# A change to a kernel

A Trainium2 kernel in Tile for eight cores. Each change is traced through the code before it is run; then its result is given, and at the end why.

## The reference

~~~python
import math
import jax, jax.numpy as jnp
from jax import lax
import numpy as np
D_MODEL = 1024
BATCH = 1
SEQ = 2048
DEPTH = 1
N_ATTN_HEADS = 4
ATTN_HEAD_DIM = 64
ATTN_V_DIM = 2 * ATTN_HEAD_DIM
ATTN_WIDTH = N_ATTN_HEADS * ATTN_V_DIM
LRU_WIDTH = D_MODEL - ATTN_WIDTH
LRU_BLOCKS = 8
LRU_BLOCK_DIM = LRU_WIDTH // LRU_BLOCKS
LRU_CONV_WIDTH = 4
LRU_CONV_LEFT = 2
LRU_C = 8.0
N_DIRECTIONS = 2
IN_WIDTH = 3 * ATTN_WIDTH + 2 * LRU_WIDTH
D_FF = 2816
FFN_CONV_WIDTH = 3
FFN_CONV_LEFT = (FFN_CONV_WIDTH - 1) // 2
Q_BLOCK = 128
NORM_EPS = 1e-6
kernel_name = "hymba_diffattn_rglru_convglu_encoder"
def rms_norm(x, g):
    xf = x.astype(jnp.float32)
    y = xf * lax.rsqrt(jnp.mean(xf * xf, axis=-1, keepdims=True) + NORM_EPS)
    return (y * g.astype(jnp.float32)).astype(x.dtype)
def depthwise_conv(x, w, b, left):
    width = w.shape[0]
    s = x.shape[1]
    xp = jnp.pad(x, ((0, 0), (left, width - 1 - left), (0, 0)))
    out = b
    for tap in range(width):
        out = out + xp[:, tap:tap + s] * w[tap]
    return out
def diff_attention(q, k, v, lam, lambda_init, subln_g):
    b, s, _ = q.shape
    qh = q.reshape(b, s, N_ATTN_HEADS, 2, ATTN_HEAD_DIM)
    kh = k.reshape(b, s, N_ATTN_HEADS, 2, ATTN_HEAD_DIM)
    vh = v.reshape(b, s, N_ATTN_HEADS, ATTN_V_DIM).astype(jnp.float32)
    scale = ATTN_HEAD_DIM ** -0.5
    slopes = jnp.exp2(-8.0 * jnp.arange(1, N_ATTN_HEADS + 1, dtype=jnp.float32) / N_ATTN_HEADS)
    key_pos = jnp.arange(s)
    def block(start):
        qb = lax.dynamic_slice_in_dim(qh, start, Q_BLOCK, axis=1)
        sc = jnp.einsum('bqhcd,bkhcd->bhcqk', qb, kh).astype(jnp.float32) * scale
        dist = jnp.abs(start + jnp.arange(Q_BLOCK)[:, None] - key_pos[None, :]).astype(jnp.float32)
        sc = sc - slopes[:, None, None, None] * dist
        p = jax.nn.softmax(sc, axis=-1)
        w = p[:, :, 0] - lam * p[:, :, 1]
        return jnp.einsum('bhqk,bkhe->bqhe', w, vh)
    starts = jnp.arange(s // Q_BLOCK) * Q_BLOCK
    o = lax.map(block, starts)
    o = jnp.moveaxis(o, 0, 1).reshape(b, s, N_ATTN_HEADS, ATTN_V_DIM)
    o = rms_norm(o, subln_g) * (1.0 - lambda_init)
    return o.reshape(b, s, ATTN_WIDTH).astype(q.dtype)
def _linear_combine(c1, c2):
    a1, b1 = c1
    a2, b2 = c2
    return a1 * a2, a2 * b1 + b2
def rg_lru(xc, w_a, b_a, w_x, b_x, lru_lambda, reverse):
    b, s, c = xc.shape
    xb = xc.reshape(b, s, LRU_BLOCKS, LRU_BLOCK_DIM)
    r = jax.nn.sigmoid(jnp.einsum('bsni,nij->bsnj', xb, w_a.astype(jnp.float32)).reshape(b, s, c)
                       + b_a.astype(jnp.float32))
    i = jax.nn.sigmoid(jnp.einsum('bsni,nij->bsnj', xb, w_x.astype(jnp.float32)).reshape(b, s, c)
                       + b_x.astype(jnp.float32))
    log_a = -LRU_C * r * jax.nn.softplus(-lru_lambda.astype(jnp.float32))
    a = jnp.exp(log_a)
    u = jnp.sqrt(-jnp.expm1(2.0 * log_a)) * (i * xc)
    _, h = lax.associative_scan(_linear_combine, (a, u), axis=1, reverse=reverse)
    return h
def recurrent_group(xr, gr, conv_w, conv_b, w_a, b_a, w_x, b_x, lru_lambda):
    xc = depthwise_conv(xr, conv_w, conv_b, LRU_CONV_LEFT).astype(jnp.float32)
    y = (rg_lru(xc, w_a[0], b_a[0], w_x[0], b_x[0], lru_lambda[0], reverse=False)
         + rg_lru(xc, w_a[1], b_a[1], w_x[1], b_x[1], lru_lambda[1], reverse=True))
    return (jax.nn.gelu(gr.astype(jnp.float32)) * y).astype(xr.dtype)
def conv_glu_ffn(h, w_up, conv_w, conv_b, w_down):
    u = depthwise_conv(h @ w_up, conv_w, conv_b, FFN_CONV_LEFT)
    gate, val = jnp.split(u, 2, axis=-1)
    return (jax.nn.gelu(gate) * val) @ w_down
def setup_float32(seed: int = 0) -> dict:
    key = jax.random.key(0)
    ks = jax.random.split(key, 24)
    f32 = jnp.float32
    def nrm(k, shape, scale):
        return jax.random.normal(k, shape, f32) * scale
    a0 = jax.random.uniform(ks[12], (DEPTH, N_DIRECTIONS, LRU_WIDTH), f32, 0.9, 0.999)
    s0 = a0 ** (1.0 / LRU_C)
    lru_lambda = jnp.log(s0) - jnp.log1p(-s0)
    return {
        "x": jax.random.normal(ks[0], (BATCH, SEQ, D_MODEL), f32),
        "attn_norm_g": 1.0 + nrm(ks[1], (DEPTH, D_MODEL), 0.02),
        "w_in": nrm(ks[2], (DEPTH, D_MODEL, IN_WIDTH), D_MODEL ** -0.5),
        "lambda_q1": nrm(ks[3], (DEPTH, ATTN_HEAD_DIM), 0.1),
        "lambda_k1": nrm(ks[4], (DEPTH, ATTN_HEAD_DIM), 0.1),
        "lambda_q2": nrm(ks[5], (DEPTH, ATTN_HEAD_DIM), 0.1),
        "lambda_k2": nrm(ks[6], (DEPTH, ATTN_HEAD_DIM), 0.1),
        "subln_g": 1.0 + nrm(ks[7], (DEPTH, ATTN_V_DIM), 0.02),
        "lru_conv_w": nrm(ks[8], (DEPTH, LRU_CONV_WIDTH, LRU_WIDTH), LRU_CONV_WIDTH ** -0.5),
        "lru_conv_b": nrm(ks[9], (DEPTH, LRU_WIDTH), 0.02),
        "lru_w_a": nrm(ks[10], (DEPTH, N_DIRECTIONS, LRU_BLOCKS, LRU_BLOCK_DIM, LRU_BLOCK_DIM), LRU_BLOCK_DIM ** -0.5),
        "lru_b_a": nrm(ks[11], (DEPTH, N_DIRECTIONS, LRU_WIDTH), 0.1),
        "lru_w_x": nrm(ks[13], (DEPTH, N_DIRECTIONS, LRU_BLOCKS, LRU_BLOCK_DIM, LRU_BLOCK_DIM), LRU_BLOCK_DIM ** -0.5),
        "lru_b_x": nrm(ks[14], (DEPTH, N_DIRECTIONS, LRU_WIDTH), 0.1),
        "lru_lambda": lru_lambda,
        "w_out": nrm(ks[15], (DEPTH, D_MODEL, D_MODEL), D_MODEL ** -0.5),
        "ffn_norm_g": 1.0 + nrm(ks[16], (DEPTH, D_MODEL), 0.02),
        "w_up": nrm(ks[17], (DEPTH, D_MODEL, 2 * D_FF), D_MODEL ** -0.5),
        "ffn_conv_w": nrm(ks[18], (DEPTH, FFN_CONV_WIDTH, 2 * D_FF), FFN_CONV_WIDTH ** -0.5),
        "ffn_conv_b": nrm(ks[19], (DEPTH, 2 * D_FF), 0.02),
        "w_down": nrm(ks[20], (DEPTH, D_FF, D_MODEL), D_FF ** -0.5),
        "final_norm_g": 1.0 + nrm(ks[21], (D_MODEL,), 0.02),
    }
def reference_float32(x, attn_norm_g, w_in, lambda_q1, lambda_k1, lambda_q2, lambda_k2, subln_g,
              lru_conv_w, lru_conv_b, lru_w_a, lru_b_a, lru_w_x, lru_b_x, lru_lambda,
              w_out, ffn_norm_g, w_up, ffn_conv_w, ffn_conv_b, w_down, final_norm_g):
    for l in range(DEPTH):
        h = rms_norm(x, attn_norm_g[l])
        proj = h @ w_in[l]
        q, k, v, xr, gr = jnp.split(
            proj, [ATTN_WIDTH, 2 * ATTN_WIDTH, 3 * ATTN_WIDTH, 3 * ATTN_WIDTH + LRU_WIDTH], axis=-1)
        lambda_init = 0.8 - 0.6 * math.exp(-0.3 * l)
        lam = (jnp.exp(jnp.sum(lambda_q1[l].astype(jnp.float32) * lambda_k1[l].astype(jnp.float32)))
               - jnp.exp(jnp.sum(lambda_q2[l].astype(jnp.float32) * lambda_k2[l].astype(jnp.float32)))
               + lambda_init)
        attn_out = diff_attention(q, k, v, lam, lambda_init, subln_g[l])
        lru_out = recurrent_group(xr, gr, lru_conv_w[l], lru_conv_b[l], lru_w_a[l], lru_b_a[l],
                                  lru_w_x[l], lru_b_x[l], lru_lambda[l])
        x = x + jnp.concatenate([attn_out, lru_out], axis=-1) @ w_out[l]
        x = x + conv_glu_ffn(rms_norm(x, ffn_norm_g[l]), w_up[l], ffn_conv_w[l], ffn_conv_b[l], w_down[l])
    return rms_norm(x, final_norm_g)
_drawn_inputs = setup_float32
def setup_float32(seed=0):
    import zlib
    import numpy as np
    out = dict(_drawn_inputs(seed))
    spreads = {}
    factors = {'lambda_q1': 3.932,
     'lambda_k1': 2.854,
     'lambda_q2': 8.0,
     'subln_g': 5.196,
     'lru_b_a': 5.804,
     'lru_b_x': 4.545,
     'ffn_norm_g': 4.282,
     'ffn_conv_b': 4.373,
     'final_norm_g': 2.746}
    for name, (base, spread) in spreads.items():
        noise = np.random.default_rng([zlib.crc32(name.encode()), seed]).standard_normal(out[name].shape)
        drawn = base * np.exp(spread * noise) if base else spread * noise
        out[name] = __import__('jax').numpy.asarray(drawn.astype(out[name].dtype))
    for name, factor in factors.items():
        out[name] = (out[name] * factor).astype(out[name].dtype)
    return out
def setup_inputs():
    return {k: jnp.asarray(v).astype(jnp.bfloat16) for k, v in setup_float32(0).items()}
def reference(**inputs):
    out = reference_float32(**{k: v.astype(jnp.float32) for k, v in inputs.items()})
    return jax.tree.map(lambda v: v.astype(jnp.bfloat16), out)
~~~

## The kernel

This version passes the check below.

~~~python
import numpy as np
import ml_dtypes
import concourse.bass as bass
import concourse.tile as tile
from concourse import mybir
BF = mybir.dt.bfloat16
F32 = mybir.dt.float32
AF = mybir.ActivationFunctionType
ALU = mybir.AluOpType
AX = mybir.AxisListType
GROUPS = [list(range(8))]
EPS = 1e-6
D = 1024
S = 2048
DFF = 2816
KB = 1024
def input_shard_spec():
    ch = ("core_a", "core_b", "hbm")
    return {
        "lru_conv_w": (None, None, ch),
        "lru_conv_b": (None, ch),
        "lru_w_a": (None, None, ch, None, None),
        "lru_b_a": (None, None, ch),
        "lru_w_x": (None, None, ch, None, None),
        "lru_b_x": (None, None, ch),
        "lru_lambda": (None, None, ch),
    }
def _tables():
    bf = ml_dtypes.bfloat16
    t = np.arange(S)
    hi, lo = (t // 128) * 128.0, (t % 128) * 1.0
    one, zero = np.ones(S), np.zeros(S)
    aug = np.zeros((8, 3, 5, S), np.float32)
    corr = np.zeros((8, 128, 128), np.float32)
    sc = np.zeros((8, 4), np.float32)
    j = np.arange(128)[:, None]
    i = np.arange(128)[None, :]
    for r in range(8):
        c = 8.0 * 2.0 ** (-2 * (r // 2 + 1))
        aug[r, 0] = np.stack([-c * hi, -c * lo, one, one, zero])
        aug[r, 1] = -aug[r, 0]
        aug[r, 1, 2:4] = -1.0
        aug[r, 2] = np.stack([one, one, c * hi, c * lo, one])
        corr[r] = -2.0 * c * np.maximum(j - i, 0)
        sc[r] = [1.0 - r % 2, -(r % 2), 0.0 if r == 0 else 1.0, 0.0 if r == 7 else 1.0]
    return aug.astype(bf), corr.astype(bf), sc
def kernel(tc, ins, outs):
    nc = tc.nc
    with tc.tile_pool(name="sb", bufs=1) as sb, tc.tile_pool(
        name="ps", bufs=1, space=bass.MemoryType.PSUM
    ) as ps:
        ET = mybir.EngineType
        with tc.manual_schedule(engines={ET.PE, ET.Activation, ET.DVE, ET.Pool, ET.SP}):
            _body(tc, nc, ins, outs, sb, ps)
def _body(tc, nc, ins, outs, sb, ps):
    pe, act, dve, pool, sp = nc.tensor, nc.scalar, nc.vector, nc.gpsimd, nc.sync
    cnt = [0]
    def T(shape, dt, off, name):
        cnt[0] += 1
        n = f"{name}_{cnt[0]}"
        return sb.tile(shape, dt, offset=off, name=n, tag=n)
    def P(shape, bank, name, dt=F32):
        cnt[0] += 1
        n = f"{name}_{cnt[0]}"
        return ps.tile(shape, dt, offset=bank * 2048, name=n, tag=n)
    cur = [0]
    def C(shape, dt, name):
        size = int(np.prod(shape[1:])) * (2 if dt == BF else 4)
        size = (size + 31) // 32 * 32
        t = T(shape, dt, cur[0], name)
        cur[0] += size
        return t
    pid = nc.partition_id()
    aug_np, corr_np, sc_np = _tables()
    id_d = nc.inline_tensor(np.eye(128).astype(ml_dtypes.bfloat16), name="id_tab")
    aug_d = nc.inline_tensor(aug_np, name="aug_tab")
    sc_d = nc.inline_tensor(sc_np, name="sc_tab")
    ct_d = nc.inline_tensor(corr_np, name="corr_tab")
    halo_d = nc.dram_tensor("halo_rows", [8, 2, D], BF)
    ident_t = C([128, 128], BF, "ident")
    corr_t = C([128, 128], BF, "corr")
    ident, corr = ident_t[:], corr_t[:]
    ident2t = C([128, 64], BF, "ident2t")
    eps = C([128, 2], F32, "eps")
    sct = C([128, 4], F32, "sct")
    gatt = C([128, 8], BF, "gatt")
    gatt32 = C([128, 8], F32, "gatt32")
    gffn = C([128, 8], BF, "gffn")
    gffn32 = C([128, 8], F32, "gffn32")
    gsub = C([128, 1], BF, "gsub")
    gsub32 = C([128, 1], F32, "gsub32")
    gfin = C([128, D], BF, "gfin")
    cwr = C([44, 4, 128], BF, "cwr")
    cw32 = C([128, 4, 44], F32, "cw32")
    lpar = C([128, 8], BF, "lpar")
    lpar32 = C([128, 8], F32, "lpar32")
    kk = C([128, 6], F32, "kk")
    wga = C([128, 2, 64], BF, "wga")
    wgx = C([128, 2, 64], BF, "wgx")
    dg = C([128, 4, 128], BF, "dg")
    lq = C([128, 4, 64], BF, "lq")
    lp = C([128, 2, 64], F32, "lp")
    ls = C([128, 4], F32, "ls")
    fac = C([128, 1], F32, "fac")
    ssq = C([128, 4], F32, "ssq")
    mhalf = C([128, 4], F32, "mhalf")
    rs = C([128, 16], F32, "rs")
    rso = C([128, 8], F32, "rso")
    fss = C([128, 8], F32, "fss")
    hcol = C([128, 8, 2], BF, "hcol")
    O_WOUT = 9 * KB
    assert cur[0] <= O_WOUT, cur[0]
    O_WUP = O_WOUT + 16 * KB
    O_WDN = O_WUP + 88 * KB
    O_R = O_WDN + 44 * KB
    cur[0] = O_R
    rQ = C([128, 8, 512], BF, "rQ")
    QR = C([128, 8, 256], BF, "QR")
    V = C([128, 16, 129], BF, "V")
    O_PT = cur[0]
    cur[0] += 6 * KB
    oS = [C([128, 8, 128], BF, "oS") for _ in range(2)]
    cS = [C([128, 8, 128], BF, "cS") for _ in range(2)]
    yr = C([128, 4, 256], BF, "yr")
    O_YSD = cur[0]
    ysd = C([64, 8, 256], BF, "ysd")
    xm = C([128, 2, D], BF, "xm")
    O_X2 = cur[0]
    x2 = C([128, 2, D], F32, "x2")
    O_TMP = cur[0]
    rX = T([64, 8, 512], BF, O_X2, "rX")
    win = T([128, 8, 2560], BF, O_WUP, "win")
    o = O_WUP + 44 * KB
    hT = T([128, 8, 256], BF, o, "hT")
    xs = T([128, 2, D], BF, o + 4 * KB, "xs")
    junk = T([128, 2, D], BF, o + 8 * KB, "junk")
    sV = T([128, 8, 2, 129], BF, o + 12 * KB, "sV")
    o = O_WUP + 66 * KB
    sX = T([64, 8, 512], BF, o, "sX")
    sQ = T([64, 8, 512], BF, o + 8 * KB, "sQ")
    x = ins["x"]
    w_in = ins["w_in"]
    for d in range(2):
        hs = slice(64 * d, 64 * d + 64)
        act.dma_start(out=lpar[hs, 7:8], in_=ins["lru_lambda"][:, d, :].rearrange("o c -> c o"))
    sp.dma_start(out=ident, in_=id_d[:, :])
    for t in range(2):
        sp.dma_start(out=xm[:, t, :], in_=x[0, bass.ds(pid * 256 + t * 128, 128), :])
    sp.dma_start(out=gatt[:], in_=ins["attn_norm_g"][0, :].rearrange("(k p) -> p k", p=128))
    def load_win(c0, n):
        sp.dma_start(
            out=win[:, :, c0 : c0 + n], in_=w_in[0, :, c0 : c0 + n].rearrange("(k p) c -> p k c", p=128)
        )
    for c0 in (1536, 2048, 1792, 2304):
        load_win(c0, 256)
    for c0 in (0, 512, 256, 768):
        load_win(c0, 256)
    load_win(1024, 256)
    load_win(1280, 256)
    pool.dma_start(out=corr, in_=ct_d[bass.ds(pid, 1), :, :].rearrange("o p f -> p (o f)"))
    pool.dma_start(out=sct[:], in_=sc_d[bass.ds(pid, 1), :].to_broadcast([128, 4]))
    warm = T([128, 512], BF, O_PT, "warm")
    dve.memset(warm[:], 0.0)
    dve.memset(eps[:, 0:1], EPS)
    dve.memset(mhalf[:], -0.5)
    dve.memset(sV[:, :, :, 128:129], 1.0)
    xr = T([128, S + 3], BF, O_WDN, "xr")
    for t_ in (wga, wgx, dg):
        dve.memset(t_[64:128], 0.0)
    pw = P([128, 512], 7, "pwarm")
    def warmup(n):
        for _ in range(n):
            pe.matmul(pw[:], warm[:, 0:128], warm[:], start=True, stop=True)
    warmup(16)
    dve.tensor_copy(kk[:, 0:1], lpar[:, 7:8])
    act.activation(kk[:, 1:2], kk[:, 0:1], AF.Abs)
    act.activation(kk[:, 1:2], kk[:, 1:2], AF.Exp, scale=-1.0)
    act.activation(kk[:, 1:2], kk[:, 1:2], AF.Ln, bias=1.0)
    def rstd(ap, n, width):
        pool.tensor_scalar(ap, ap, 1.0 / n, EPS, ALU.mult, ALU.add)
        pool.tensor_tensor(ap, ap, mhalf[:, 0:width], ALU.pow)
    act.activation(junk[:, 0, :], xm[:, 0, :], AF.Square, accum_out=ssq[:, 0:1])
    dve.tensor_tensor_reduce(
        junk[:, 1, :], xm[:, 1, :], xm[:, 1, :], 1.0, 0.0, ALU.mult, ALU.add, ssq[:, 1:2]
    )
    dve.tensor_copy(gatt32[:], gatt[:])
    rstd(ssq[:, 0:1], D, 1)
    rstd(ssq[:, 1:2], D, 1)
    pool.memset(rQ[64:128], 0.0)
    pool.memset(QR[64:128], 0.0)
    for t_, i in ((rQ[64:69, :, 0:256], 0), (QR[64:69, :, :], 1), (rQ[64:69, :, 256:512], 2)):
        pool.dma_start(
            out=t_, in_=aug_d[bass.ds(pid, 1), i, :, :].rearrange("o r (R t) -> (o r) R t", R=8)
        )
    for d in range(2):
        hs = slice(64 * d, 64 * d + 64)
        pool.dma_start(out=lpar[hs, 0:4], in_=ins["lru_conv_w"][0].rearrange("t c -> c t"))
        pool.dma_start(out=lpar[hs, 4:5], in_=ins["lru_conv_b"].rearrange("o c -> c o"))
        pool.dma_start(out=lpar[hs, 5:6], in_=ins["lru_b_a"][:, d, :].rearrange("o c -> c o"))
        pool.dma_start(out=lpar[hs, 6:7], in_=ins["lru_b_x"][:, d, :].rearrange("o c -> c o"))
    pool.dma_start(out=wga[0:64], in_=ins["lru_w_a"][0, :, 0].rearrange("d i j -> i d j"))
    pool.dma_start(out=wgx[0:64], in_=ins["lru_w_x"][0, :, 0].rearrange("d i j -> i d j"))
    for i, nm in enumerate(("lambda_q1", "lambda_k1", "lambda_q2", "lambda_k2")):
        pool.dma_start(out=lq[:, i, :], in_=ins[nm][:, :].to_broadcast([128, 64]))
    pool.memset(xr[64:128, :], 0.0)
    pool.memset(xr[0:64, 0:2], 0.0)
    pool.memset(xr[0:64, S + 2 : S + 3], 0.0)
    for t in range(2):
        dve.tensor_scalar(xs[:, t, :], xm[:, t, :], ssq[:, t : t + 1], None, ALU.mult)
    for t in range(2):
        tp = P([128, 8, 128], t, "tp", BF)
        for k in range(8):
            pe.transpose(tp[:, k, :], xs[:, t, k * 128 : (k + 1) * 128], ident)
        for k in range(8):
            dst, g = hT[:, k, t * 128 : (t + 1) * 128], gatt32[:, k : k + 1]
            if k % 2:
                act.activation(dst, tp[:, k, :], AF.Copy, scale=g)
            else:
                dve.tensor_scalar(dst, tp[:, k, :], g, None, ALU.mult)
    warmup(6)
    dve.tensor_scalar(kk[:, 2:3], kk[:, 0:1], -1.0, 0.0, ALU.mult, ALU.max)
    dve.tensor_tensor(kk[:, 3:4], kk[:, 1:2], kk[:, 2:3], ALU.add)
    dve.tensor_scalar(kk[:, 4:5], kk[:, 3:4], -4.0, None, ALU.mult)
    dve.tensor_scalar(kk[:, 5:6], kk[:, 3:4], 4.0, None, ALU.mult)
    kneg, kpos = kk[:, 4:5], kk[:, 5:6]
    nbk = [0]
    def proj(c0, name):
        nbk[0] += 1
        pg = P([128, 256], 4 + nbk[0] % 4, name)
        for k in range(8):
            pe.matmul(pg[:], win[:, k, c0 : c0 + 128], hT[:, k, :], start=k == 0, stop=k == 7)
        return pg
    def proj_qk(m):
        pg = proj(128 * m, "pq")
        for e in range(2):
            dve.tensor_copy(sQ[:, 2 * m + e, 0:256], pg[64 * e : 64 * e + 64, :])
        pg = proj(512 + 128 * m, "pk")
        for e in range(2):
            act.copy(sQ[:, 2 * m + e, 256:512], pg[64 * e : 64 * e + 64, :])
    def proj_v(t):
        nbk[0] += 1
        pv = P([128, 4, 128], 4 + nbk[0] % 4, "pv")
        for k in range(8):
            pe.matmul(
                pv[:], hT[:, k, t * 128 : (t + 1) * 128], win[:, k, 1024:1536], start=k == 0, stop=k == 7
            )
        for c in range(2):
            (act.copy if c else dve.tensor_copy)(sV[:, c::2, t, 0:128], pv[:])
    def alltoall(dst, src, pattern="R p S c -> S p R c", **kw):
        with tc.collective(replica_groups=GROUPS, shared_outs=[dst], sems=1) as cc:
            (recv,) = cc.sems
            cc.remote_dma_broadcast_einops(dst, src, remote_sem=recv, rearrange=pattern, **kw)
            cc.wait_inc(recv, 16, acquire=[dst])
    xcb = T([128, S], BF, O_WDN + 5 * KB, "xcb")
    th_r = T([128, S], F32, O_WDN + 9 * KB, "th_r")
    th_i = T([128, S], BF, O_WDN + 17 * KB, "th_i")
    aa = T([128, S], F32, O_WDN + 21 * KB, "aa")
    tau = T([128, S], BF, O_WDN + 29 * KB, "tau")
    uu = T([128, S], BF, O_WDN + 33 * KB, "uu")
    hh = T([128, S], BF, O_WDN + 9 * KB, "hh")
    def conv(c):
        px = P([128, 512], c % 2, "px")
        for t in range(4):
            pe.matmul(px[:], dg[:, t, :], xr[:, c * 512 + t : c * 512 + t + 512], start=t == 0, stop=t == 3)
        dve.tensor_scalar(xcb[:, c * 512 : c * 512 + 512], px[:], lpar32[:, 4:5], None, ALU.add)
    def gates(c):
        cs = slice(c * 512, (c + 1) * 512)
        for w, i, dst in ((wga, 5, th_r), (wgx, 6, th_i)):
            pr = P([128, 512], i - 3, "pr")
            pe.matmul(pr[:], w[:].rearrange("i d j -> i (d j)"), xcb[:, cs], start=True, stop=True)
            act.activation(dst[:, cs], pr[:], AF.Tanh, bias=lpar32[:, i : i + 1], scale=0.5)
        act.activation(aa[:, cs], th_r[:, cs], AF.Exp, bias=kneg, scale=kneg)
        act.activation(tau[:, cs], th_r[:, cs], AF.Tanh, bias=kpos, scale=kpos)
        dve.scalar_tensor_tensor(th_i[:, cs], th_i[:, cs], 1.0, xcb[:, cs], ALU.add, ALU.mult)
        dve.scalar_tensor_tensor(uu[:, cs], aa[:, cs], 0.25, aa[:, cs], ALU.mult, ALU.mult)
        dve.scalar_tensor_tensor(tau[:, cs], uu[:, cs], 0.25, tau[:, cs], ALU.add, ALU.mult)
    for m in range(4):
        pg = proj(1536 + 128 * m, "pxr")
        for e in range(2):
            dve.tensor_copy(sX[:, 2 * m + e, 0:256], pg[64 * e : 64 * e + 64, :])
        pg = proj(2048 + 128 * m, "pgr")
        for e in range(2):
            act.activation(sX[:, 2 * m + e, 256:512], pg[64 * e : 64 * e + 64, :], AF.Gelu_apprx_tanh)
        if m == 2:
            dve.tensor_copy(lpar32[:], lpar[:])
            dve.tensor_scalar(lpar32[:, 5:7], lpar32[:, 5:7], 0.5, None, ALU.mult)
            for h in range(2):
                hs = slice(64 * h, 64 * h + 64)
                dve.tensor_copy(ident2t[hs, :], ident[hs, hs])
                for t in range(4):
                    dve.tensor_scalar(
                        dg[0:64, t, hs], ident[0:64, 0:64], lpar32[0:64, t : t + 1], None, ALU.mult
                    )
    alltoall(rX[:], sX[:])
    proj_qk(0)
    proj_qk(1)
    dve.tensor_tensor(lp[:], lq[:, 0:4:2, :], lq[:, 1:4:2, :], ALU.mult)
    dve.tensor_reduce(ls[:, 0:2], lp[:], AX.X, ALU.add)
    dve.tensor_copy(xr[0:64, 2 : S + 2].rearrange("p (R t) -> p R t", R=8), rX[:, :, 0:256])
    proj_qk(2)
    conv(0)
    proj_qk(3)
    conv(1)
    alltoall(rQ[0:64], sQ[:])
    gates(0)
    proj_v(0)
    conv(2)
    gates(1)
    proj_v(1)
    Vr = V[:].rearrange("p (R t) v -> p R (t v)", R=8)
    alltoall(Vr, sV[:].rearrange("p S t v -> p S (t v)"))
    conv(3)
    act.activation(ls[:, 2:4], ls[:, 0:2], AF.Exp)
    dve.tensor_copy(QR[0:64, :, :], rQ[0:64, :, 0:256])
    gates(2)
    gates(3)
    dve.tensor_tensor(ls[:, 0:1], ls[:, 2:3], ls[:, 3:4], ALU.subtract)
    dve.tensor_scalar(ls[:, 1:2], ls[:, 0:1], 0.2, None, ALU.add)
    dve.scalar_tensor_tensor(fac[:], ls[:, 1:2], sct[:, 1:2], sct[:, 0:1], ALU.mult, ALU.add)
    sp.dma_start(out=gffn[:], in_=ins["ffn_norm_g"][0, :].rearrange("(k p) -> p k", p=128))
    sp.dma_start(out=gsub[:], in_=ins["subln_g"].rearrange("o p -> p o"))
    for t in range(3):
        sp.dma_start(out=cwr[:, t, :], in_=ins["ffn_conv_w"][0, t, :].rearrange("(k p) -> k p", p=128))
    sp.dma_start(out=cwr[:, 3, :], in_=ins["ffn_conv_b"][0, :].rearrange("(k p) -> k p", p=128))
    sp.dma_start(out=gfin[:], in_=ins["final_norm_g"].rearrange("(o n) -> o n", o=1).to_broadcast([128, D]))
    wout = T([128, 8, D], BF, O_WOUT, "wout")
    w_out = ins["w_out"]
    pool.tensor_copy(wout[0:1, 0, 0:1], V[0:1, 0, 0:1])
    for f in range(4):
        sp.dma_start(out=wout[:, f, :], in_=w_out[0, 128 * f : 128 * f + 128, :])
    for r in range(8):
        sp.dma_start(
            out=wout[16 * r : 16 * r + 16, 4:8, :],
            in_=w_out[0, 512 + 64 * r : 576 + 64 * r, :].rearrange("(f p) n -> p f n", p=16),
        )
    wup = [T([128, 2, 2 * DFF], BF, O_WUP + 22 * KB * q, "wup") for q in range(4)]
    wdn = [T([128, D], BF, O_WDN + 2 * KB * f, "wdn") for f in range(22)]
    def load_wup(i, after):
        k, h = i // 2, i % 2
        dst = wup[k // 2][:, k % 2, h * DFF : (h + 1) * DFF]
        pool.tensor_copy(dst[0:1, 0:1], after)
        sp.dma_start(out=dst, in_=ins["w_up"][0, k * 128 : k * 128 + 128, h * DFF : (h + 1) * DFF])
    def load_wdn(f, after):
        dst = wdn[f][:]
        pool.tensor_copy(dst[0:1, 0:1], after)
        sp.dma_start(out=dst, in_=ins["w_down"][0, f * 128 : f * 128 + 128, :])
    steps = [(par, hf, jp) for par in range(2) for hf in range(2) for jp in range(8)]
    pts, pos = {}, {}
    def scores(g):
        par, hf, jp = steps[g]
        blocks = [par + 2 * (4 * hf + b) for b in range(4)]
        ts = slice(par * 128, par * 128 + 128)
        qv = [rQ[:, 4 * hf : 4 * hf + 4, ts], QR[:, 4 * hf : 4 * hf + 4, ts]]
        s = P([128, 2, 512], 4 * (1 - g % 2), "s")
        for jj in range(2):
            j = 2 * jp + jj
            kt = rQ[:, jp, 256 + jj * 128 : 384 + jj * 128]
            nr = sum(1 for b in blocks if b < j)
            dia = j in blocks
            if nr:
                pe.matmul(
                    s[:, jj, 0 : nr * 128], kt, qv[1][:, 0:nr, :], start=True, stop=True, skip_group_check=True
                )
            if nr < 4:
                pe.matmul(
                    s[:, jj, nr * 128 : 512], kt, qv[0][:, nr:4, :], start=True, stop=not dia,
                    skip_group_check=True,
                )
            if dia:
                pe.matmul(
                    s[:, jj, nr * 128 : nr * 128 + 128], ident, corr, start=False, stop=True,
                    skip_group_check=True,
                )
        pt = T([128, 2, 512], BF, O_PT + 2 * KB * (g % 3), "pt")
        act.activation(pt[:], s[:], AF.Exp, scale=0.125)
        pts[g] = pt
    def pv(g):
        par, hf, jp = steps[g]
        if jp == 0:
            pos[g // 8] = [P([128, 2, 129], 6 + b, "po") for b in range(2)]
        po = pos[g // 8]
        for b2 in range(2):
            for jj in range(2):
                j = 2 * jp + jj
                for e in range(2):
                    b = 2 * b2 + e
                    pe.matmul(
                        po[b2][:, e, :], pts[g][:, jj, b * 128 : (b + 1) * 128], V[:, j, :],
                        start=j == 0 and e == 0, stop=j == 15, skip_group_check=True,
                    )
        if jp == 7:
            g0 = (g // 8) * 4
            for b in range(2):
                r2 = rs[:, g0 + 2 * b : g0 + 2 * b + 2]
                dve.reciprocal(r2, po[b][:, :, 128:129])
                dve.tensor_scalar(r2, r2, fac[:, 0:1], None, ALU.mult)
                for e in range(2):
                    c = 2 * b + e
                    dve.tensor_scalar(
                        oS[par][:, 4 * hf + c, :], po[b][:, e, 0:128], rs[:, g0 + c : g0 + c + 1], None, ALU.mult
                    )
    def attn(g0, g1, fill):
        for g in range(g0, g1):
            if g + 1 < 32:
                scores(g + 1)
            if g % 2 == 0:
                load_wup(g // 2, pts[g][0:1, 0, 0:1])
            pv(g)
            for fn in fill.get(g, ()):
                fn()
    def lru_sqrt():
        for c in range(4):
            cs = slice(c * 512, (c + 1) * 512)
            act.activation(tau[:, cs], tau[:, cs], AF.Sqrt)
            dve.tensor_tensor(uu[:, cs], tau[:, cs], th_i[:, cs], ALU.mult)
        dve.tensor_tensor_scan(hh[0:64, :], aa[0:64, :], uu[0:64, :], 0.0, ALU.mult, ALU.add)
        dve.tensor_tensor_scan(
            hh[64:128, ::-1], aa[64:128, ::-1], uu[64:128, ::-1], 0.0, ALU.mult, ALU.add
        )
    def lru_out(c):
        py = P([64, 2, 256], 2 + c % 2, "py")
        pe.matmul(py[:], ident2t[:], hh[:, c * 512 : (c + 1) * 512], start=True, stop=True)
        dve.tensor_tensor(
            ysd[:, 2 * c : 2 * c + 2, :], py[:], rX[:, 2 * c : 2 * c + 2, 256:512], ALU.mult
        )
    def lru_send():
        alltoall(yr[:], ysd[:], "R (f p) S c -> S (R p) f c", sizes=dict(f=4))
    hf1 = T([128, 8, 128], BF, O_TMP, "hf1")
    hf2 = T([128, 8, 134], BF, O_YSD, "hf2")
    class Mix:
        def __init__(self, t):
            ob = O_WDN + 22 * KB + 7 * KB * t
            self.t = t
            self.od = T([128, 4, 128], BF, ob, "od")
            self.osq = T([128, 4, 128], BF, ob + KB, "osq")
            self.onT = T([128, 4, 128], BF, ob + 2 * KB, "onT")
            self.hs = T([128, D], BF, ob + 3 * KB, "hs")
            self.xq = T([128, D], BF, ob + 5 * KB, "xq")
        def a(self):
            t, od = self.t, self.od
            dve.tensor_tensor(od[:], cS[t][:, 0:8:2, :], cS[t][:, 1:8:2, :], ALU.add)
            self.ro = rso[:, 4 * t : 4 * t + 4]
            for h in range(4):
                if t == 0:
                    dve.tensor_tensor_reduce(
                        self.osq[:, h, :], od[:, h, :], od[:, h, :], 1.0, 0.0, ALU.mult, ALU.add,
                        self.ro[:, h : h + 1],
                    )
                else:
                    act.activation(self.osq[:, h, :], od[:, h, :], AF.Square, accum_out=self.ro[:, h : h + 1])
            rstd(self.ro, 128, 4)
        def b(self):
            od = self.od
            for h in range(4):
                dve.tensor_scalar(od[:, h, :], od[:, h, :], self.ro[:, h : h + 1], None, ALU.mult)
            tq = P([128, 4, 128], 2, "tq", BF)
            for h in range(4):
                pe.transpose(tq[:, h, :], od[:, h, :], ident)
            if self.t == 0:
                dve.tensor_scalar(self.onT[:], tq[:], gsub32[:, 0:1], None, ALU.mult)
            else:
                act.activation(self.onT[:], tq[:], AF.Copy, scale=gsub32[:, 0:1])
        def c(self, i):
            t = self.t
            if i == 0:
                self.px2 = P([128, 2, 512], 2, "px2")
            ts = slice(t * 128, (t + 1) * 128)
            h = i // 2
            for f in range(4 * (i % 2), 4 * (i % 2) + 4):
                lhs = yr[:, f, ts] if f < 4 else self.onT[:, f - 4, :]
                pe.matmul(
                    self.px2[:, h, :], lhs, wout[:, (f + 4) % 8, h * 512 : (h + 1) * 512], start=f == 0, stop=f == 7
                )
            if i % 2:
                hsl = slice(h * 512, (h + 1) * 512)
                dve.tensor_tensor(x2[:, t, hsl], self.px2[:, h, :], xm[:, t, hsl], ALU.add)
        def d(self):
            t = self.t
            self.ss = fss[:, t : t + 1]
            if t == 0:
                dve.tensor_tensor_reduce(
                    self.xq[:], x2[:, t, :], x2[:, t, :], 1.0, 0.0, ALU.mult, ALU.add, self.ss
                )
            else:
                act.activation(self.xq[:], x2[:, t, :], AF.Square, accum_out=self.ss)
            rstd(self.ss, D, 1)
        def e(self):
            t, hs = self.t, self.hs
            if t == 0:
                dve.tensor_scalar(hs[:], x2[:, t, :], self.ss, None, ALU.mult)
            else:
                act.activation(hs[:], x2[:, t, :], AF.Copy, scale=self.ss)
        def f(self):
            tp = P([128, 8, 128], 2, "tpn", BF)
            for k in range(8):
                pe.transpose(tp[:, k, :], self.hs[:, k * 128 : (k + 1) * 128], ident)
            for k in range(8):
                g = gffn32[:, k : k + 1]
                if self.t == 0:
                    dve.tensor_scalar(hf1[:, k, :], tp[:, k, :], g, None, ALU.mult)
                elif k % 2:
                    dve.tensor_scalar(hf2[:, k, 5:133], tp[:, k, :], g, None, ALU.mult)
                else:
                    act.activation(hf2[:, k, 5:133], tp[:, k, :], AF.Copy, scale=g)
    def ffn_params():
        pc = P([128, 4, 44], 3, "pc", BF)
        for i in range(4):
            pe.transpose(pc[:, i, :], cwr[:, i, :], ident[0:44, 0:44])
        dve.tensor_copy(cw32[:], pc[:])
        dve.tensor_copy(gffn32[:], gffn[:])
        dve.tensor_scalar(gsub32[:], gsub[:], 0.8, None, ALU.mult)
    scores(0)
    fill = {0: [lru_sqrt], 8: [lambda: lru_out(0), lambda: lru_out(1)], 9: [lambda: lru_out(2), lambda: lru_out(3)],
            10: [lru_send], 12: [ffn_params]}
    attn(0, 16, fill)
    alltoall(cS[0][:], oS[0][:])
    m0, m1 = Mix(0), Mix(1)
    attn(16, 32, {18: [m0.a], 20: [m0.b], 22: [lambda: m0.c(0)], 23: [lambda: m0.c(1)], 24: [lambda: m0.c(2)],
                  25: [lambda: m0.c(3)], 26: [m0.d], 28: [m0.e], 29: [m0.f]})
    alltoall(cS[1][:], oS[1][:])
    gt1 = T([128, 22, 128], BF, O_R, "gt1")
    gt2 = T([128, 22, 132], BF, O_R + 6 * KB, "gt2")
    nfb = [0]
    def up(hsrc, n, gt, g0, fill):
        m = n - 2
        prev = None
        def finish(f, ac, gl):
            act.activation(gl[:, 0:m], ac[:, 0, 0:m], AF.Gelu_apprx_tanh)
            pool.tensor_tensor(gt[:, f, g0 : g0 + m], gl[:, 0:m], ac[:, 1, 0:m], ALU.mult)
        for f in range(22):
            nfb[0] += 1
            i = nfb[0]
            pu = P([128, 2, n], (0, 1, 4, 5)[i % 4], "pu")
            ac = T([128, 2, 132], F32, O_R + 12 * KB + 1056 * (i % 6), "ac")
            gl = T([128, 132], BF, O_R + 12 * KB + 6336 + 288 * (i % 6), "gl")
            fis = (f, f + 22)
            for half, fi in enumerate(fis):
                for k in range(8):
                    pe.matmul(
                        pu[:, half, :], wup[k // 2][:, k % 2, fi * 128 : (fi + 1) * 128], hsrc[:, k, :],
                        start=k == 0, stop=k == 7,
                    )
            for half, fi in enumerate(fis):
                act.activation(
                    ac[:, half, 0:m], pu[:, half, 1 : m + 1], AF.Identity,
                    bias=cw32[:, 3, fi : fi + 1], scale=cw32[:, 1, fi : fi + 1],
                )
            for tap in (0, 2):
                for half, fi in enumerate(fis):
                    dve.scalar_tensor_tensor(
                        ac[:, half, 0:m], pu[:, half, tap : tap + m], cw32[:, tap, fi : fi + 1], ac[:, half, 0:m],
                        ALU.mult, ALU.add,
                    )
            if prev:
                finish(*prev)
            prev = (f, ac, gl)
            for fn in fill.get(f, ()):
                fn()
        finish(*prev)
    def halo():
        with tc.collective(replica_groups=GROUPS, shared_outs=[halo_d[:, :, :]], sems=2) as cc:
            for i, src in enumerate((m0.hs[0:1, :], m1.hs[127:128, :])):
                cc.remote_dma_broadcast_einops(
                    halo_d[:, i, :], src, remote_sem=cc.sems[i], repeat="R p c -> S (R p) c"
                )
                cc.wait_inc(cc.sems[i], 16, acquire=[halo_d[:, i, :]])
        with nc.allow_non_contiguous_dma(reason="halo"):
            for i, off in ((0, 7), (1, 1)):
                sp.dma_start(
                    out=hcol[:, :, i],
                    in_=halo_d[bass.ds((pid + off) % 8, 1), 1 - i, :].rearrange("o (k p) -> p (o k)", p=128),
                )
    def halo_in():
        for i, col in ((0, 0), (1, 133)):
            dve.scalar_tensor_tensor(
                hf2[:, :, col], hcol[:, :, i], sct[:, 2 + i : 3 + i], gffn32[:], ALU.mult, ALU.mult
            )
        dve.tensor_copy(hf2[:, :, 1:3], hf1[:, :, 0:2])
        dve.tensor_copy(hf2[:, :, 3:5], hf1[:, :, 126:128])
    def wd(f0, f1):
        def run():
            for f in range(f0, f1):
                load_wdn(f, hf2[0:1, 0, 133:134] if f >= 11 else cS[1][0:1, 0, 0:1])
        return run
    up(hf1, 128, gt1, 1, {3: [m1.a], 5: [m1.b, wd(0, 3)], 7: [lambda: m1.c(0), wd(3, 6)], 8: [lambda: m1.c(1)],
                          9: [lambda: m1.c(2)], 10: [lambda: m1.c(3)], 11: [m1.d, wd(6, 11)], 13: [m1.e, halo], 14: [m1.f],
                          20: [halo_in, wd(11, 22)]})
    up(hf2, 134, gt2, 0, {})
    pool.tensor_copy(gt1[:, :, 0:128:127], gt2[:, :, 0:4:3])
    for t in (1, 0):
        gsrc = gt2[:, :, 4:132] if t else gt1
        pd = P([128, 2, 512], 6 if t else 2, "pd")
        xo = T([128, D], F32, O_WUP + 4 * KB * t, "xo")
        jk = T([128, D], BF, O_WUP + 8 * KB + 2 * KB * t, "jk")
        fin = T([128, D], BF, O_WUP + 12 * KB + 2 * KB * t, "fin")
        ev = T([128, 8, D], BF, O_WUP + 20 * KB + 16 * KB * t, "ev")
        fs = fss[:, 2 + 3 * t : 5 + 3 * t]
        for h in range(2):
            hsl = slice(h * 512, (h + 1) * 512)
            for f in range(22):
                pe.matmul(
                    pd[:, h, :], gsrc[:, f, :], wdn[f][:, hsl], start=f == 0, stop=f == 21
                )
            dve.tensor_tensor(xo[:, hsl], pd[:, h, :], x2[:, t, hsl], ALU.add)
            act.activation(jk[:, hsl], xo[:, hsl], AF.Square, accum_out=fs[:, h : h + 1])
        dve.tensor_tensor(fs[:, 2:3], fs[:, 0:1], fs[:, 1:2], ALU.add)
        rstd(fs[:, 2:3], D, 1)
        dve.scalar_tensor_tensor(fin[:], xo[:], fs[:, 2:3], gfin[:], ALU.mult, ALU.mult)
        with tc.collective(replica_groups=GROUPS, shared_outs=[ev[:]], sems=1) as cc:
            (recv,) = cc.sems
            cc.remote_dma_broadcast_einops(ev[:], fin[:], remote_sem=recv, repeat="R p f -> S p R f")
            cc.wait_inc(recv, 16, acquire=[ev[:]])
        nc.sync.dma_start(
            out=outs[0][0].rearrange("(r t p) n -> t p r n", r=8, t=2)[t], in_=ev[:]
        )
~~~

## The check

Each version is built for the chip and then run in the instruction-level simulator with its race detector on. The run must end, and the outputs must be finite and agree with the reference within bounds. A version can fail by a data race, a semaphore race, a deadlock, NaN or inf, wrong values, a read of memory that it has not written, or a refusal by the build. The simulator fills memory that was never written with NaN and refuses most reads of bytes that still belong to an earlier tile. Tile gives a tile its slot at its first write; tiles of one tag take their slots in the order in which the code first writes them, while other ready work may be reordered; a deadlock over slots is found when the kernel is built. The race detector takes semaphore waits and drains, with what follows from them, as order. Queue order serves between TensorE's matmuls and transposes, except in the row-tile case below; on another engine it does not order a compute instruction's write after an earlier compute instruction's read, whatever the distance. It also counts as data races, when nothing orders them, two engines on one PSUM bank and 32-partition quadrant, reads included; two matmuls from different row tiles of one tiling mode into one bank and quadrant; and two Pool instructions in which different Q7 cores both read or both write the same 16 partitions, the cores being counted from each operand's start partition. A wait on an engine's compute instruction covers its earlier compute instructions. Most reads of SBUF or PSUM bytes last written under another tensor's name are refused, padding included.

## Change 1, to the kernel above

~~~diff
--- before.py
+++ after.py
@@ -143,7 +143,7 @@
     for d in range(2):
         hs = slice(64 * d, 64 * d + 64)
         act.dma_start(out=lpar[hs, 7:8], in_=ins["lru_lambda"][:, d, :].rearrange("o c -> c o"))
-    sp.dma_start(out=ident, in_=id_d[:, :])
+    act.dma_start(out=ident, in_=id_d[:, :])
     for t in range(2):
         sp.dma_start(out=xm[:, t, :], in_=x[0, bass.ds(pid * 256 + t * 128, 128), :])
     sp.dma_start(out=gatt[:], in_=ins["attn_norm_g"][0, :].rearrange("(k p) -> p k", p=128))
@@ -157,41 +157,8 @@
         load_win(c0, 256)
     load_win(1024, 256)
     load_win(1280, 256)
-    pool.dma_start(out=corr, in_=ct_d[bass.ds(pid, 1), :, :].rearrange("o p f -> p (o f)"))
-    pool.dma_start(out=sct[:], in_=sc_d[bass.ds(pid, 1), :].to_broadcast([128, 4]))
-    warm = T([128, 512], BF, O_PT, "warm")
-    dve.memset(warm[:], 0.0)
-    dve.memset(eps[:, 0:1], EPS)
-    dve.memset(mhalf[:], -0.5)
-    dve.memset(sV[:, :, :, 128:129], 1.0)
-    xr = T([128, S + 3], BF, O_WDN, "xr")
-    for t_ in (wga, wgx, dg):
-        dve.memset(t_[64:128], 0.0)
-    pw = P([128, 512], 7, "pwarm")
-    def warmup(n):
-        for _ in range(n):
-            pe.matmul(pw[:], warm[:, 0:128], warm[:], start=True, stop=True)
-    warmup(16)
-    dve.tensor_copy(kk[:, 0:1], lpar[:, 7:8])
-    act.activation(kk[:, 1:2], kk[:, 0:1], AF.Abs)
-    act.activation(kk[:, 1:2], kk[:, 1:2], AF.Exp, scale=-1.0)
-    act.activation(kk[:, 1:2], kk[:, 1:2], AF.Ln, bias=1.0)
-    def rstd(ap, n, width):
-        pool.tensor_scalar(ap, ap, 1.0 / n, EPS, ALU.mult, ALU.add)
-        pool.tensor_tensor(ap, ap, mhalf[:, 0:width], ALU.pow)
-    act.activation(junk[:, 0, :], xm[:, 0, :], AF.Square, accum_out=ssq[:, 0:1])
-    dve.tensor_tensor_reduce(
-        junk[:, 1, :], xm[:, 1, :], xm[:, 1, :], 1.0, 0.0, ALU.mult, ALU.add, ssq[:, 1:2]
-    )
-    dve.tensor_copy(gatt32[:], gatt[:])
-    rstd(ssq[:, 0:1], D, 1)
-    rstd(ssq[:, 1:2], D, 1)
-    pool.memset(rQ[64:128], 0.0)
-    pool.memset(QR[64:128], 0.0)
-    for t_, i in ((rQ[64:69, :, 0:256], 0), (QR[64:69, :, :], 1), (rQ[64:69, :, 256:512], 2)):
-        pool.dma_start(
-            out=t_, in_=aug_d[bass.ds(pid, 1), i, :, :].rearrange("o r (R t) -> (o r) R t", R=8)
-        )
+    for i, nm in enumerate(("lambda_q1", "lambda_k1", "lambda_q2", "lambda_k2")):
+        sp.dma_start(out=lq[:, i, :], in_=ins[nm][:, :].to_broadcast([128, 64]))
     for d in range(2):
         hs = slice(64 * d, 64 * d + 64)
         pool.dma_start(out=lpar[hs, 0:4], in_=ins["lru_conv_w"][0].rearrange("t c -> c t"))
@@ -200,11 +167,38 @@
         pool.dma_start(out=lpar[hs, 6:7], in_=ins["lru_b_x"][:, d, :].rearrange("o c -> c o"))
     pool.dma_start(out=wga[0:64], in_=ins["lru_w_a"][0, :, 0].rearrange("d i j -> i d j"))
     pool.dma_start(out=wgx[0:64], in_=ins["lru_w_x"][0, :, 0].rearrange("d i j -> i d j"))
-    for i, nm in enumerate(("lambda_q1", "lambda_k1", "lambda_q2", "lambda_k2")):
-        pool.dma_start(out=lq[:, i, :], in_=ins[nm][:, :].to_broadcast([128, 64]))
-    pool.memset(xr[64:128, :], 0.0)
-    pool.memset(xr[0:64, 0:2], 0.0)
-    pool.memset(xr[0:64, S + 2 : S + 3], 0.0)
+    warm = T([128, 512], BF, O_PT, "warm")
+    dve.memset(warm[:], 0.0)
+    dve.memset(eps[:, 0:1], EPS)
+    dve.memset(mhalf[:], -0.5)
+    dve.memset(sV[:, :, :, 128:129], 1.0)
+    xr = T([128, S + 3], BF, O_WDN, "xr")
+    pw = P([128, 512], 7, "pwarm")
+    def warmup(n):
+        for _ in range(n):
+            pe.matmul(pw[:], warm[:, 0:128], warm[:], start=True, stop=True)
+    warmup(16)
+    def rstd(ap, eps=EPS):
+        if eps:
+            pool.tensor_scalar(ap, ap, eps, None, ALU.add)
+        pool.tensor_tensor(ap, ap, mhalf[:, 0 : ap.shape[1]], ALU.pow)
+    act.activation(junk[:, 0, :], xm[:, 0, :], AF.Square, scale=D**-0.5, accum_out=ssq[:, 0:1])
+    dve.tensor_tensor_reduce(
+        junk[:, 1, :], xm[:, 1, :], xm[:, 1, :], 1.0 / D, EPS, ALU.mult, ALU.add, ssq[:, 1:2]
+    )
+    dve.tensor_copy(gatt32[:], gatt[:])
+    dve.tensor_copy(kk[:, 0:1], lpar[:, 7:8])
+    act.activation(kk[:, 1:2], kk[:, 0:1], AF.Abs)
+    act.activation(kk[:, 1:2], kk[:, 1:2], AF.Exp, scale=-1.0)
+    act.activation(kk[:, 1:2], kk[:, 1:2], AF.Ln, bias=1.0)
+    rstd(ssq[:, 0:1])
+    rstd(ssq[:, 1:2], 0.0)
+    pool.dma_start(out=corr, in_=ct_d[bass.ds(pid, 1), :, :].rearrange("o p f -> p (o f)"))
+    pool.dma_start(out=sct[:], in_=sc_d[bass.ds(pid, 1), :].to_broadcast([128, 4]))
+    for t_, i in ((rQ[64:69, :, 0:256], 0), (QR[64:69, :, :], 1), (rQ[64:69, :, 256:512], 2)):
+        pool.dma_start(
+            out=t_, in_=aug_d[bass.ds(pid, 1), i, :, :].rearrange("o r (R t) -> (o r) R t", R=8)
+        )
     for t in range(2):
         dve.tensor_scalar(xs[:, t, :], xm[:, t, :], ssq[:, t : t + 1], None, ALU.mult)
     for t in range(2):
@@ -218,6 +212,10 @@
             else:
                 dve.tensor_scalar(dst, tp[:, k, :], g, None, ALU.mult)
     warmup(6)
+    for t_ in (wga[64:128], wgx[64:128], dg[64:128], xr[64:128, :], rQ[64:128], QR[64:128]):
+        dve.memset(t_, 0.0)
+    dve.memset(xr[0:64, 0:2], 0.0)
+    dve.memset(xr[0:64, S + 2 : S + 3], 0.0)
     dve.tensor_scalar(kk[:, 2:3], kk[:, 0:1], -1.0, 0.0, ALU.mult, ALU.max)
     dve.tensor_tensor(kk[:, 3:4], kk[:, 1:2], kk[:, 2:3], ALU.add)
     dve.tensor_scalar(kk[:, 4:5], kk[:, 3:4], -4.0, None, ALU.mult)
@@ -294,21 +292,21 @@
     alltoall(rX[:], sX[:])
     proj_qk(0)
     proj_qk(1)
-    dve.tensor_tensor(lp[:], lq[:, 0:4:2, :], lq[:, 1:4:2, :], ALU.mult)
-    dve.tensor_reduce(ls[:, 0:2], lp[:], AX.X, ALU.add)
     dve.tensor_copy(xr[0:64, 2 : S + 2].rearrange("p (R t) -> p R t", R=8), rX[:, :, 0:256])
     proj_qk(2)
     conv(0)
     proj_qk(3)
-    conv(1)
     alltoall(rQ[0:64], sQ[:])
     gates(0)
     proj_v(0)
-    conv(2)
-    gates(1)
+    conv(1)
     proj_v(1)
     Vr = V[:].rearrange("p (R t) v -> p R (t v)", R=8)
     alltoall(Vr, sV[:].rearrange("p S t v -> p S (t v)"))
+    gates(1)
+    dve.tensor_tensor(lp[:], lq[:, 0:4:2, :], lq[:, 1:4:2, :], ALU.mult)
+    dve.tensor_reduce(ls[:, 0:2], lp[:], AX.X, ALU.add)
+    conv(2)
     conv(3)
     act.activation(ls[:, 2:4], ls[:, 0:2], AF.Exp)
     dve.tensor_copy(QR[0:64, :, :], rQ[0:64, :, 0:256])
@@ -443,16 +441,20 @@
             for h in range(4):
                 if t == 0:
                     dve.tensor_tensor_reduce(
-                        self.osq[:, h, :], od[:, h, :], od[:, h, :], 1.0, 0.0, ALU.mult, ALU.add,
+                        self.osq[:, h, :], od[:, h, :], od[:, h, :], 1.0 / 128, EPS, ALU.mult, ALU.add,
                         self.ro[:, h : h + 1],
                     )
                 else:
-                    act.activation(self.osq[:, h, :], od[:, h, :], AF.Square, accum_out=self.ro[:, h : h + 1])
-            rstd(self.ro, 128, 4)
+                    act.activation(
+                        self.osq[:, h, :], od[:, h, :], AF.Square, scale=128**-0.5, accum_out=self.ro[:, h : h + 1]
+                    )
+            rstd(self.ro, EPS * t)
         def b(self):
             od = self.od
             for h in range(4):
                 dve.tensor_scalar(od[:, h, :], od[:, h, :], self.ro[:, h : h + 1], None, ALU.mult)
+        def b2(self):
+            od = self.od
             tq = P([128, 4, 128], 2, "tq", BF)
             for h in range(4):
                 pe.transpose(tq[:, h, :], od[:, h, :], ident)
@@ -463,27 +465,27 @@
         def c(self, i):
             t = self.t
             if i == 0:
-                self.px2 = P([128, 2, 512], 2, "px2")
+                self.px2 = [P([128, 512], 2 + h, "px2") for h in range(2)]
             ts = slice(t * 128, (t + 1) * 128)
             h = i // 2
             for f in range(4 * (i % 2), 4 * (i % 2) + 4):
                 lhs = yr[:, f, ts] if f < 4 else self.onT[:, f - 4, :]
                 pe.matmul(
-                    self.px2[:, h, :], lhs, wout[:, (f + 4) % 8, h * 512 : (h + 1) * 512], start=f == 0, stop=f == 7
+                    self.px2[h][:], lhs, wout[:, (f + 4) % 8, h * 512 : (h + 1) * 512], start=f == 0, stop=f == 7
                 )
             if i % 2:
                 hsl = slice(h * 512, (h + 1) * 512)
-                dve.tensor_tensor(x2[:, t, hsl], self.px2[:, h, :], xm[:, t, hsl], ALU.add)
+                dve.tensor_tensor(x2[:, t, hsl], self.px2[h][:], xm[:, t, hsl], ALU.add)
         def d(self):
             t = self.t
             self.ss = fss[:, t : t + 1]
             if t == 0:
                 dve.tensor_tensor_reduce(
-                    self.xq[:], x2[:, t, :], x2[:, t, :], 1.0, 0.0, ALU.mult, ALU.add, self.ss
+                    self.xq[:], x2[:, t, :], x2[:, t, :], 1.0 / D, EPS, ALU.mult, ALU.add, self.ss
                 )
             else:
-                act.activation(self.xq[:], x2[:, t, :], AF.Square, accum_out=self.ss)
-            rstd(self.ss, D, 1)
+                act.activation(self.xq[:], x2[:, t, :], AF.Square, scale=D**-0.5, accum_out=self.ss)
+            rstd(self.ss, EPS * t)
         def e(self):
             t, hs = self.t, self.hs
             if t == 0:
@@ -515,7 +517,7 @@
     attn(0, 16, fill)
     alltoall(cS[0][:], oS[0][:])
     m0, m1 = Mix(0), Mix(1)
-    attn(16, 32, {18: [m0.a], 20: [m0.b], 22: [lambda: m0.c(0)], 23: [lambda: m0.c(1)], 24: [lambda: m0.c(2)],
+    attn(16, 32, {18: [m0.a], 19: [m0.b], 20: [m0.b2], 22: [lambda: m0.c(0)], 23: [lambda: m0.c(1)], 24: [lambda: m0.c(2)],
                   25: [lambda: m0.c(3)], 26: [m0.d], 28: [m0.e], 29: [m0.f]})
     alltoall(cS[1][:], oS[1][:])
     gt1 = T([128, 22, 128], BF, O_R, "gt1")
@@ -582,14 +584,14 @@
             for f in range(f0, f1):
                 load_wdn(f, hf2[0:1, 0, 133:134] if f >= 11 else cS[1][0:1, 0, 0:1])
         return run
-    up(hf1, 128, gt1, 1, {3: [m1.a], 5: [m1.b, wd(0, 3)], 7: [lambda: m1.c(0), wd(3, 6)], 8: [lambda: m1.c(1)],
-                          9: [lambda: m1.c(2)], 10: [lambda: m1.c(3)], 11: [m1.d, wd(6, 11)], 13: [m1.e, halo], 14: [m1.f],
+    up(hf1, 128, gt1, 1, {2: [m1.a], 4: [m1.b], 6: [m1.b2, wd(0, 3)], 7: [lambda: m1.c(0), wd(3, 6)], 8: [lambda: m1.c(1)],
+                          9: [lambda: m1.c(2)], 10: [lambda: m1.c(3)], 11: [m1.d, wd(6, 11)], 13: [m1.e, halo], 15: [m1.f],
                           20: [halo_in, wd(11, 22)]})
     up(hf2, 134, gt2, 0, {})
     pool.tensor_copy(gt1[:, :, 0:128:127], gt2[:, :, 0:4:3])
     for t in (1, 0):
         gsrc = gt2[:, :, 4:132] if t else gt1
-        pd = P([128, 2, 512], 6 if t else 2, "pd")
+        pd = [P([128, 512], (6 if t else 2) + h, "pd") for h in range(2)]
         xo = T([128, D], F32, O_WUP + 4 * KB * t, "xo")
         jk = T([128, D], BF, O_WUP + 8 * KB + 2 * KB * t, "jk")
         fin = T([128, D], BF, O_WUP + 12 * KB + 2 * KB * t, "fin")
@@ -599,12 +601,12 @@
             hsl = slice(h * 512, (h + 1) * 512)
             for f in range(22):
                 pe.matmul(
-                    pd[:, h, :], gsrc[:, f, :], wdn[f][:, hsl], start=f == 0, stop=f == 21
-                )
-            dve.tensor_tensor(xo[:, hsl], pd[:, h, :], x2[:, t, hsl], ALU.add)
-            act.activation(jk[:, hsl], xo[:, hsl], AF.Square, accum_out=fs[:, h : h + 1])
+                    pd[h][:], gsrc[:, f, :], wdn[f][:, hsl], start=f == 0, stop=f == 21
+                )
+            dve.tensor_tensor(xo[:, hsl], pd[h][:], x2[:, t, hsl], ALU.add)
+            act.activation(jk[:, hsl], xo[:, hsl], AF.Square, scale=D**-0.5, accum_out=fs[:, h : h + 1])
         dve.tensor_tensor(fs[:, 2:3], fs[:, 0:1], fs[:, 1:2], ALU.add)
-        rstd(fs[:, 2:3], D, 1)
+        rstd(fs[:, 2:3])
         dve.scalar_tensor_tensor(fin[:], xo[:], fs[:, 2:3], gfin[:], ALU.mult, ALU.mult)
         with tc.collective(replica_groups=GROUPS, shared_outs=[ev[:]], sems=1) as cc:
             (recv,) = cc.sems
~~~

### Trace

1. Hunks, in order.
 - `ident` load moves from the SP queue to the ACT queue.
 - The early block is rearranged. The `lq` loads go from Pool to SP. The `lpar`, `wga`, `wgx` loads on Pool come earlier. `corr`, `sct` and the three `aug_d` loads come after `rstd`. The Pool memsets of `rQ[64:128]`, `QR[64:128]` and `xr`, and the DVE memsets of `wga`, `wgx`, `dg`, are removed here.
 - `rstd` changes signature. The 1/n and eps move into the sum of squares.
 - After `warmup(6)`, DVE memsets cover `wga/wgx/dg/xr/rQ/QR` partitions 64:128 and the `xr` edges.
 - `conv(1)`, `conv(2)`, `gates(1)` and the lambda products shift relative to the alltoalls.
 - `Mix.a`, `Mix.d` and the tail use the new scales. `b` splits into `b`/`b2`. `px2` and `pd` become two one-bank tiles each (2,3 and 6,7 or 2,3). Fill tables are renumbered.

2. `ident` on ACT: `act.dma_start(out=ident, in_=id_d[:, :])` is a plain HWDGE load, and ACT is one of the two engines that issue those. Readers are the transposes, `dg` and `ident2t`. Same tensor name, written before any reader in program order, so Tile supplies the waits. Closed.

3. `lq` on SP: shape [128, 64] per index i, same destination, read by `lp` after `alltoall(Vr, ...)`. It is a bf16 to bf16 broadcast load with no cast. Closed by the unchanged read `lq[:, 0:4:2, :]`.

4. Does `rstd` keep the mathematics? For t=0: ACT computes Square(x·D^-0.5), whose accumulated sum is mean(x²). Then `tensor_scalar(ap, ap, eps, None, ALU.add)` and the pow by -0.5. For t=1: the reduce has scale 1.0/D and initial EPS, giving mean + EPS, and `rstd(ssq[:, 1:2], 0.0)` skips the add. The operand slots carried 1.0 and 0.0 before, which are the neutral scale and initial value for that reading. `mhalf[:, 0 : ap.shape[1]]` has width 1 for `ssq`, 4 for `ro`, 1 for `ss` and `fs`. `mhalf` is memset by DVE before.

5. `Mix.a` for t=0 passes 1/128 and EPS, then `rstd(self.ro, EPS * t)` with t=0 gives 0.0 and skips. For t=1 it scales by 128**-0.5 and adds EPS. `Mix.d` has the same pattern with D. At the tail, fs[0]+fs[1] with Square scale D**-0.5 yields the mean, and `rstd(fs[:, 2:3])` adds EPS. All agree.

6. The zero fill. Who writes `rQ` partitions 64..127, and in which order? In the printed earlier text: `pool.memset(rQ[64:128], 0.0)`, `pool.memset(QR[64:128], 0.0)`, and only then the loop of `aug_d` DMAs into `rQ[64:69, :, 0:256]`, `QR[64:69, :, :]`, `rQ[64:69, :, 256:512]`. In the new text the loop over `t_, i` stands before the `xs` scaling. After the transposes and `warmup(6)` comes
`for t_ in (wga[64:128], wgx[64:128], dg[64:128], xr[64:128, :], rQ[64:128], QR[64:128]): dve.memset(t_, 0.0)`.
First trip: `wga[64:128]`. Fifth: `rQ[64:128]`, all 8×512 columns of partitions 64 to 127. Sixth: `QR[64:128]`, all 8×256. Partitions 64..68 lie inside both.

7. Is that a race rather than an ordered overwrite? The DMA write and the DVE write are on tracked tiles, and Tile derives WAW dependencies from the traced program. The DVE memset therefore waits for the Pool DMA's completion and then writes zeros. Order is definite: the augment rows are loaded, then erased. Does anything write them again? Later writes to `rQ` and `QR` are `alltoall(rQ[0:64], sQ[:])` and `dve.tensor_copy(QR[0:64, :, :], ...)`, both on partitions 0:64 only. Rows 64..68 stay zero until `scores` reads them.

8. Effect in `scores`. `kt = rQ[:, jp, 256 + jj*128 : ...]` and `qv` use all 128 partitions, so the contraction over rows 64..68 carried -c·hi, -c·lo, the ones, and c·hi, c·lo for keys. These are the ALiBi distance terms. At g=0, jp=0, j=0, par=0, hf=0: blocks 0,2,4,6, nr=0, dia true; the product now holds only q·k, and `corr` adds -2c·max(j-i,0) on the diagonal block. Middle g=12 (par 0, hf 1, jp 4, blocks 8,10,12,14): j=8 is diagonal, j=9 has nr=1; no distance term in either. Last g=31 likewise. With r=0, c = 8·2^-2 = 2, and after `scale=0.125` the lost penalty is 0.25 per position: hundreds of units at far keys. Softmax that should be local becomes spread over every position.

9. Is it finite? q·k/8 is of ordinary size, `corr` is non-positive, and each row has off-diagonal keys whose scores are moderate, so the denominators from V's ones column are positive. No NaN appears. The heads' outputs change entirely, and the sub-layer rms norm rescales them to normal size, so the attention half of the mixture is wrong on every token. That reaches x2 and then the FFN.

10. Other members of the memset loop. `wga[64:128]` and `wgx[64:128]`: the loads touch `[0:64]` only. `dg[64:128]`: `dg[0:64, t, hs]` is written later at m==2. `xr[64:128]` and the edges 0:2 and S+2: written before `conv(0)`, while the copy fills 2:S+2. These keep their contents.

11. Recurrent reorder. `conv(1)` now follows `gates(0)`, and `gates(1)` follows `conv(1)`; `conv(2)`, `conv(3)` precede `gates(2)`, `gates(3)`. Banks 0/1 alternate for `px` and 2/3 for `pr`. Each `gates(c)` reads `xcb` of its own c, already written. Closed.

12. PSUM splits. `px2` takes banks 2 and 3. `tq` (bank 2) is evacuated in `b2` before `c(0)`; `tpn` in `f` takes bank 2 after `d`/`e`, when the x2 adds have read both halves. `pd` occupies 6,7 for t=1, after `po` is spent, and 2,3 for t=0. Each matmul output is 512 fp32, one bank. Fills run a, b, b2, c in order at 18,19,20,22 and 2,4,6,7; `m1.f` at 15 still precedes `halo_in` at 20. Closed.

13. Deadlock check: the DVE memset waits on Pool DMAs, which follow `rstd` on Pool, which needs ACT and DVE squares issued earlier. No cycle.

14. Weighing: one certain fault on every schedule, the zeroing of the augment rows of `rQ` and `QR` after their load. It raises no error and leaves finite numbers. The forecast is a mismatch against the reference.

Verdict before the run: it gives wrong values (chance of passing: 3 in 100).

### Result

The version gave wrong values.

~~~text
AssertionError: relative error 1.210845e+00 > 2e-2
assert 1.2108445669707186 < 0.02
~~~

## Trying a fix

Steps 6 to 8 found this fault: the relative error 1.210845e+00 against the bound 2e-2 is the mismatch they forecast from the erased augment rows. The repair must make the `aug_d` loads the last writers of those rows; moving them keeps the change's DVE memsets.

~~~diff
--- before.py
+++ after.py
@@ -196,8 +196,4 @@
     pool.dma_start(out=corr, in_=ct_d[bass.ds(pid, 1), :, :].rearrange("o p f -> p (o f)"))
     pool.dma_start(out=sct[:], in_=sc_d[bass.ds(pid, 1), :].to_broadcast([128, 4]))
-    for t_, i in ((rQ[64:69, :, 0:256], 0), (QR[64:69, :, :], 1), (rQ[64:69, :, 256:512], 2)):
-        pool.dma_start(
-            out=t_, in_=aug_d[bass.ds(pid, 1), i, :, :].rearrange("o r (R t) -> (o r) R t", R=8)
-        )
     for t in range(2):
         dve.tensor_scalar(xs[:, t, :], xm[:, t, :], ssq[:, t : t + 1], None, ALU.mult)
@@ -217,4 +213,8 @@
     dve.memset(xr[0:64, 0:2], 0.0)
     dve.memset(xr[0:64, S + 2 : S + 3], 0.0)
+    for t_, i in ((rQ[64:69, :, 0:256], 0), (QR[64:69, :, :], 1), (rQ[64:69, :, 256:512], 2)):
+        pool.dma_start(
+            out=t_, in_=aug_d[bass.ds(pid, 1), i, :, :].rearrange("o r (R t) -> (o r) R t", R=8)
+        )
     dve.tensor_scalar(kk[:, 2:3], kk[:, 0:1], -1.0, 0.0, ALU.mult, ALU.max)
     dve.tensor_tensor(kk[:, 3:4], kk[:, 1:2], kk[:, 2:3], ALU.add)
~~~

Each load now waits for the DVE memset of its tile, and every later write to `rQ` and `QR` stays in partitions 0 to 63, so `scores` reads the distance rows. Pool waits for DVE before the first alltoall, but those memsets wait on nothing that Pool issues later, so no cycle arises. No space is added. The residual risk is a smaller numerical slip in the new scales of `rstd`, hidden until now by the large error. Chance of passing: 91 in 100.

The patched version passed the check.

The run confirms that loading the augment rows after the zero fill brings the result within the bound; the patched version was not run on a chip. It cures the fault. It gives up the loads' place ahead of the `xs` scaling: the loads now wait for the DVE memsets of their tiles. Zeroing `rQ[64:128]` and `QR[64:128]` ahead of unmoved loads would also mend it. The forecast's slip in the new scales did not show; no run tested those alone.

## Why change 1 failed

The rule that decides the case comes from the code: of two ordered writes to the same bytes, the later stays. Tile supplies the order, so the detector has nothing to report. In the first kernel the same order protected the rows: `pool.memset(rQ[64:128], 0.0)` and `pool.memset(QR[64:128], 0.0)` stood before the loads. A chip would be harmed by the failing version, as it too would compute with zeroed rows.

The trace in hindsight. Steps 6 and 7 decided it by placing the late memset after the `aug_d` loads and showing that no later write touches partitions 64 to 68; step 8 gave the effect. Step 1 says that eps moves into the sum of squares; that holds only for `tensor_tensor_reduce`, since after `AF.Square` it is still added in `rstd`, as steps 4 and 5 have it. The readers of `ident` listed in step 2 leave out the diagonal matmul of `ident` and `corr` in `scores`, to no effect. Recounted: g=12 gives blocks 8, 10, 12, 14, with nr=0 at j=8 and nr=1 at j=9; 8·2^-2·0.125 is 0.25.

Step 4 inferred the scale and initial-value slots of `tensor_tensor_reduce` from their old neutral values, and step 7 took the write order from Tile. The wait in step 13 is reversed in the patched version: the loads wait for the memsets, still without a cycle. The patched version keeps the new `rstd` scaling, the PSUM splits and the shifted fills, so the check accepts those together. No second fault showed.

To carry over. When a zero fill moves or is merged into a loop, list every write to the same partitions and confirm that the fill still comes before any load that lies inside its range. A tracked overwrite raises no race, so only the values show it.
